# A change to a kernel

A Trainium2 kernel in raw Bass. Each change is traced through the code before it is run; then its result is given, and at the end why.

## The inputs

From the reference program:

~~~python
D_MODEL = 1024
BATCH = 1
SEQ = 1024
DEPTH = 1
DEC_BATCH = 8
DEC_SEQ = 4
PAST_LEN = 8192
PAGE_SIZE = 128
HGRN_KD = 128
HGRN_HEADS = D_MODEL // HGRN_KD
HGRN_VD = D_MODEL // HGRN_HEADS
HGRN_K = HGRN_HEADS * HGRN_KD
HGRN_V = HGRN_HEADS * HGRN_VD
CHUNK = 16
CONV_DIM = D_MODEL
CONV_WIDTH = 31
D_FF = -(-8 * D_MODEL // (3 * 256)) * 256
EPS = 1e-6
IN_SIZES = (HGRN_K, HGRN_K, HGRN_V, HGRN_V, CONV_DIM, CONV_DIM, D_MODEL, D_MODEL)
IN_COLS = sum(IN_SIZES)
IN_SPLITS = tuple(int(s) for s in np.cumsum(IN_SIZES)[:-1])
kernel_name = "hgrn2_conformer_gated_hybrid_step"
_drawn_inputs = setup_inputs
def setup_inputs(seed: int = 0) -> dict:
    key = jax.random.key(seed)
    ks = jax.random.split(key, 24)
    f32 = jnp.float32
    nrm = lambda k, shape, s: jax.random.normal(k, shape, f32) * s
    d = D_MODEL
    return {
        "x_prompt": nrm(ks[0], (BATCH, SEQ, d), 1.0),
        "x_sample": nrm(ks[1], (DEC_BATCH, DEC_SEQ, d), 1.0),
        "state_hgrn": nrm(ks[2], (DEPTH, DEC_BATCH, HGRN_HEADS, HGRN_KD, HGRN_VD), 0.5),
        "state_conv": nrm(ks[3], (DEPTH, DEC_BATCH, CONV_WIDTH - 1, CONV_DIM), 0.5),
        "c_prompt": nrm(ks[4], (BATCH, d), 1.0),
        "c_sample": nrm(ks[5], (DEC_BATCH, d), 1.0),
        "w_ada": nrm(ks[6], (DEPTH, d, 6 * d), 0.5 * d ** -0.5),
        "b_ada": nrm(ks[7], (DEPTH, 6 * d), 0.02),
        "norm_mix_w": 1.0 + nrm(ks[8], (DEPTH, d), 0.02),
        "w_in": nrm(ks[9], (DEPTH, d, IN_COLS), d ** -0.5),
        "b_in": nrm(ks[10], (DEPTH, IN_COLS), 0.02),
        "lb_logits": nrm(ks[11], (DEPTH + 1, HGRN_K), 1.0),
        "hgrn_norm_w": 1.0 + nrm(ks[12], (DEPTH, HGRN_V), 0.02),
        "conv_dw_w": nrm(ks[13], (DEPTH, CONV_WIDTH, CONV_DIM), CONV_WIDTH ** -0.5),
        "conv_dw_b": nrm(ks[14], (DEPTH, CONV_DIM), 0.02),
        "conv_ln_w": 1.0 + nrm(ks[15], (DEPTH, CONV_DIM), 0.02),
        "conv_ln_b": nrm(ks[16], (DEPTH, CONV_DIM), 0.02),
        "w_out": nrm(ks[17], (DEPTH, HGRN_V + CONV_DIM, d), (HGRN_V + CONV_DIM) ** -0.5),
        "norm_ffn_w": 1.0 + nrm(ks[18], (DEPTH, d), 0.02),
        "w_ffn_in": nrm(ks[19], (DEPTH, d, 2 * D_FF), d ** -0.5),
        "w_ffn_out": nrm(ks[20], (DEPTH, D_FF, d), D_FF ** -0.5),
        "norm_final_w": 1.0 + nrm(ks[21], (d,), 0.02),
    }
def setup_inputs(seed=0):
    import zlib
    import numpy as np
    out = dict(_drawn_inputs(seed))
    spreads = {}
    factors = {'norm_mix_w': 2.902,
     'hgrn_norm_w': 8.0,
     'conv_dw_b': 8.0,
     'conv_ln_w': 8.0,
     'conv_ln_b': 8.0,
     'norm_ffn_w': 8.0,
     'norm_final_w': 2.747}
    for name, (base, spread) in spreads.items():
        noise = np.random.default_rng([zlib.crc32(name.encode()), seed]).standard_normal(out[name].shape)
        drawn = base * np.exp(spread * noise) if base else spread * noise
        out[name] = __import__('jax').numpy.asarray(drawn.astype(out[name].dtype))
    for name, factor in factors.items():
        out[name] = (out[name] * factor).astype(out[name].dtype)
    return out
~~~

## The kernel

This version passes the check below. Parts that the changes do not touch are left out, as marked.

~~~python
import itertools
from contextlib import ExitStack
import concourse.bass as bass
from concourse import mybir
F32, F32R, I32 = mybir.dt.float32, mybir.dt.float32r, mybir.dt.int32
ACT = mybir.ActivationFunctionType
ALU = mybir.AluOpType
ds = bass.ds
P = 128
D = 1024
NJ = D // P
TP = 1024
# ... lines 13 to 15 left out
G, GW = 3, T // 3
# ... lines 17 to 24 left out
NF = FF // P
# ... lines 26 to 64 left out
R_Y = R_X2 + 2 * G
R_Y_GRP = 1 + 1 + 2 * 3
# ... lines 67 to 83 left out
TAIL0_AT = {1: 0, 3: 1, 7: 2, 8: 3, 9: 4, 10: 5, 11: 6, 12: 7}
# ... lines 85 to 91 left out
CHUNKS = tuple((c * P, min(P, GW - c * P)) for c in range((GW + P - 1) // P))
# ... lines 93 to 106 left out
class Idx:
    def __init__(self, n, i=None, per=0):
        assert per % 2 == 0
        self.n, self.i, self.per = n, i, per
    def __add__(self, m):
        return Idx(self.n + m, self.i, self.per)
    @property
    def v(self):
        return self.n if self.i is None else self.i * self.per + self.n
    @property
    def half(self):
        return self.n // 2 if self.i is None else self.i * (self.per // 2) + self.n // 2
    @property
    def par(self):
        return self.n % 2
def wait(eng, sem, value):
    if isinstance(value, int) and value <= 0:
        return
    eng.wait_ge(sem, value)
# ... lines 126 to 138 left out
def wait_apart(eng, met, sem, value):
    if isinstance(value, int):
        wait(eng, sem, value)
# ... lines 142 to 166 left out
def program(nc, x_prompt, x_sample, state_hgrn, state_conv, c_prompt, c_sample, w_ada, b_ada, norm_mix_w, w_in, b_in,
# ... lines 168 to 205 left out
    ystage = at("ystage", [P, D], F32, B1 + (2 * NF + 1) * GW * 4)
# ... lines 207 to 225 left out
    S, S0 = r("S", [P, NC, P]), r("S0", [P, NS, P])
# ... lines 227 to 298 left out
    R = [ctx.enter_context(nc.psum_tensor(f"R{i}", [P, 512], F32)) for i in range(2)]
    def sem(name):
        return ctx.enter_context(nc.semaphore(name))
# ... lines 302 to 307 left out
    fill_done, fill_evac = sem("fill_done"), two("fill_evac")
# ... lines 309 to 318 left out
    vchain, gchain = sem("vchain"), sem("gchain")
# ... lines 320 to 346 left out
    y_staged = sem("y_staged")
# ... lines 348 to 357 left out
    def zfree(tile):
        return z_free[tile.par], tile.half + 1
    def evac(fill):
        return fill_evac[fill.par], fill.half + 1
    def loaded(b):
        return w_loaded[b.par], (b.half + 1) * 16
# ... lines 364 to 395 left out
    def ybank(c, hf):
        return R[hf] if c == 0 else Z[c - 1][:, 1 + hf, :]
    def yout(c):
        return (ta, ystage, tb)[c]
    def store_last(eng, c, hf):
        c0, m = CHUNKS[c]
# ... lines 402 to 432 left out
    with ctx:
        block = ctx.enter_context(nc.Block())
        @block.sync
        def _(sp):
            def load_block(b, src, n=8):
                wait_apart(sp, met, w_split, 0 if b.i is None and b.n < 2 else (b + (-1)).v)
# ... lines 439 to 489 left out
            def store_urow(hh, fill):
                wait_apart(sp, met, *evac(fill))
# ... lines 492 to 494 left out
            def store_state(hh, fill):
                wait_apart(sp, met, *evac(fill))
                sp.dma_start(st_prompt[0, 0, ds(hh.v, 1), :, :].rearrange("o k v -> (o k) v"), S[:, NC - 1, :]) \
                    .then_inc(state_stored, 16)
            def store_s0(hh, fill):
                sp.wait_ge(*evac(fill))
                sp.dma_start(st_sample[0, :, ds(hh.v, 1), :, :].rearrange("s o k v -> k (s o) v"), S0[:, :, :]) \
                    .then_inc(s0_stored, 16)
            def load_s0(hh):
                wait(sp, s0_stored, hh.v * 16)
                sp.dma_start(S0[:, :, :], state_hgrn[0, :, ds(hh.v, 1), :, :].rearrange("s o k v -> k (s o) v")) \
                    .then_inc(s0_loaded, 16)
            def store_o(hh, fill):
                sp.wait_ge(*evac(fill))
                sp.dma_start(merged[ds(hh.v, 1), :, :].rearrange("o p t -> (o p) t"), O[:, :]).then_inc(m_stored, 16)
            def second_ada(hh, fill):
                sp.wait_ge(fill_done, fill.v + 1)
                load_ada(hh, 1)
            def next_ada(hh, fill):
                wait_apart(sp, met, *evac(fill))
                load_ada(hh + 1, 0)
            def recurrence_io(j, hh, f, before, f_before):
                if before is not None:
# ... lines 518 to 520 left out
                if hh is not None:
# ... lines 522 to 528 left out
            def body(h, t0, f, rec):
                for j in range(NT):
                    first = h.i is None and h.n == 0
                    load_block(t0 + j, win_v[:, :, ds(h.v * P + ORDER[j] * D, P)]) if not (first and j < 4) else None
                    if j == (4 if first else 1):
# ... lines 534 to 537 left out
                        wait(sp, conv_done, h.v)
# ... lines 539 to 542 left out
                    early = h.i is None and h.n < 2
# ... lines 544 to 547 left out
            def load_m(c):
                g, m = divmod(c, M2)
                if g:
                    wait(sp, m_split, c - MBUF + 1)
# ... lines 552 to 554 left out
            for j in range(NJ):
# ... lines 556 to 564 left out
                if j == 5:
                    sp.wait_ge(m_stored, 16 * (NJ - 1))
                    sp.wait_ge(centred, NJ)
                    sp.wait_ge(fill_done, rec7(N_KTS).n + 1)
# ... lines 569 to 581 left out
            def load_residual(n):
                g, half = divmod(n, 2)
                rows = slice(half * NJ // 2, (half + 1) * NJ // 2)
# ... lines 585 to 609 left out
            for n in range(G * NJ):
# ... lines 611 to 614 left out
                for part in RESIDUAL_AT.get(n, ()):
# ... lines 616 to 619 left out
                for _ in M_AT.get(n, ()):
                    c = next(ahead, None)
                    if c is not None:
# ... lines 623 to 625 left out
            def ffn_out_block(g, n, kk, i=None):
                at_j = n * P if i is None else (i * 2 + n) * P
                load_block(Idx(B_OUT[g] + 3 * n + kk, i, 0 if i is None else 6),
                           wfo_v[:, 8 * kk:8 * kk + OUT_K[kk], ds(at_j, P)], OUT_K[kk])
            def store_y(g, c):
                c0, m = CHUNKS[c]
                sp.wait_ge(*evac(Idx(R_Y + R_Y_GRP * g + 2 * c + 3)))
                sp.dma_start(y_prompt[0, g * GW + c0:g * GW + c0 + m, :], ystage[0:m, 0:D]).then_inc(y_staged, 16)
# ... lines 634 to 708 left out
            for c in range(len(CHUNKS)):
                sp.wait_ge(y_scaled[1], c + 1)
                store_last(sp, c, 1)
            sp.wait_ge(y_staged, 16 * (G - 1) * len(CHUNKS))
            for hf in range(2):
                sp.wait_ge(y_stored[hf], 16 * (len(CHUNKS) + 1))
# ... lines 715 to 719 left out
        def _(pe):
# ... lines 721 to 723 left out
            for j in range(NJ):
                last = transpose(R[0][:, j * NSEQ:(j + 1) * NSEQ], crow[:, j * P:(j + 1) * P], ident[0:NSEQ, 0:NSEQ])
            last.then_inc(p0_done, 1)
            def vectors():
                pe.wait_ge(rows_loaded, 16 * 12)
                col = 0
                for tile, n in enumerate((NVA, NVB, NDW // 2, NDW // 2)):
                    last = transpose(R[1][:, col:col + n], vrow[0:n, tile, :], ident[0:n, 0:n])
                    col += n
                last.then_inc(p0_done, 1)
            def turn_tokens(t):
                pe.wait_ge(x_loaded[t], 16)
                m = tokens(t)
                for n in range(2 * t, 2 * t + 2):
                    wait(pe, x_evac, n - 2)
# ... lines 739 to 743 left out
            def root_row(t):
                m = tokens(t)
                pe.wait_ge(rms_ready, t + 1)
                wait(pe, row_copied, t - 2)
                mm(row_bank(t), rs9[0:m, t:t + 1].to_broadcast([m, P]), ident[0:m, 0:m], start=True, stop=True) \
                    .then_inc(row_made, 1)
            def conditioning(j):
# ... lines 751 to 753 left out
                wait(pe, mod_read, j - 1)
                for sec in (SH1, SC1):
                    for kt in range(NJ):
                        group = 32 * (kt % 4)
                        last = mm(R[j % 2][group:group + 32, sec * P:(sec + 1) * P], ct[:, kt, :],
                                  ada_w[j % WADA][:, sec, kt, :], start=kt < 4, stop=kt >= 4)
                last.then_inc(ada_done, 1)
            def fold_groups(j):
                pe.wait_ge(acols_ready, j + 1)
                for sec in (SH1, SC1):
                    last = mm(R[j % 2][:, FOLD_COL + sec * 16:FOLD_COL + sec * 16 + NSEQ], acols[:, j % 2, sec, :], fold[:, :],
# ... lines 765 to 795 left out
            def hist_turn(n):
# ... lines 797 to 799 left out
                wait(pe, hist_evac, n - 1)
                m = NS // 2 * HIST
                for j in range(2):
                    for row_tile in range(2):
                        c = (2 * j + row_tile) * m
                        last = transpose(R[n % 2][:, c:c + m], hrow[:, row_tile, (2 * n + j) * P:(2 * n + j + 1) * P],
# ... lines 806 to 808 left out
            def products(b, outs, n, hi, lo, first, last_block, at_slot=None, slots=(), before_row=None):
                whi, wlo = w_hi[b.par], w_lo[b.par]
                pe.wait_ge(w_split, b.v + 1)
                for kt in range(n):
                    if before_row is not None:
# ... lines 814 to 840 left out
            def small(fill):
                if fill.i is None and fill.n < 2:
                    pe.wait_ge(hist_evac, 4)
                else:
                    pe.wait_ge(*evac(fill + (-2)))
                return R[fill.par]
# ... lines 847 to 862 left out
            def rec_fill(n, hh, fill, of):
                def ready(m):
                    pe.wait_ge(operands_ready, hh.v * NREADY + m)
                def read(m):
                    pe.wait_ge(*evac(of(m)))
# ... lines 868 to 939 left out
                elif n == N_KVS0:
                    ready(R_VBLK)
                    both = bank, small(fill + 1)
                    mm(both[0][:, :], ktok_s[0:TS, :], vblk[0:TS, :, :], start=True, stop=True).then_inc(fill_done, 1)
# ... lines 944 to 955 left out
                last.then_inc(fill_done, 1)
# ... lines 957 to 961 left out
            def body(h, t0, f, rec):
                first = h.i is None and h.n == 0
                at = [HIST_SLOT if first else 0]
                def slot():
# ... lines 966 to 968 left out
                    if rec and n is not None:
# ... lines 970 to 975 left out
            def last_slot():
# ... lines 977 to 998 left out
                last.then_inc(fill_done, 1)
            for j in range(NJ):
                z_tile(Idx(ZT + j), last_slot, LAST_AFTER, j == NJ - 1)
            def x2_fill(g, n):
# ... lines 1003 to 1009 left out
                last.then_inc(fill_done, 1)
            for n in range(G * NJ):
                g, j = divmod(n, NJ)
                pe.wait_ge(*zfree(Idx(Z_OUT + n - 2)))
                for kk in range(2):
                    fill = X2_BESIDE.get(g, {}).get(j) if kk == 1 else None
                    products(Idx(Z_OUT + 2 * n + kk), [Z[n % 2][:, 0, 0:GW]], NJ,
                             lambda kt, _: m_hi[kk][:, kt, group(g)], lambda kt, _: m_lo[kk][:, kt, group(g)],
                             kk == 0, kk == 1, lambda: x2_fill(g - 1, fill), () if fill is None else (5,),
                             (lambda kt: pe.wait_ge(m_split, M2 * g + NJ * kk + kt + 1)) if j == 0 else None)
            def tail_fill(g, n):
                fill = R_Y + R_Y_GRP * g
# ... lines 1022 to 1028 left out
                else:
                    if n == 2:
                        pe.wait_ge(*evac(Idx(fill + 1)))
                    (c0, m), hf = CHUNKS[(n - 2) // 2], n % 2
                    for j in range(4):
                        last = tr(bank[0:m, j * P:(j + 1) * P], x2[:, 4 * hf + j, g * GW + c0:g * GW + c0 + m], P)
                last.then_inc(fill_done, 1)
            def in_tile(f, x2_beside=None):
                t = Idx(T_FFN + f.n, f.i, f.per)
                pe.wait_ge(*zfree(t + (-2)))
                for kk in range(2):
                    products(Idx(B_FFN + 2 * f.n + kk, f.i, 2 * f.per), [Z[t.par][:, kk, 0:GW]], NJ,
                             lambda kt, _: h2_hi[:, kt, group(0)], lambda kt, _: h2_lo[:, kt, group(0)], True, True)
                    if kk == 1 and x2_beside is not None:
                        x2_fill(G - 1, x2_beside)
            pe.wait_ge(h2_ready, NJ)
            for f in range(PEELED0):
                in_tile(Idx(f), X2_AT.get(f))
# ... lines 1047 to 1049 left out
            def ffn_out(g, n, i=None, beside=None, slots=()):
                per = 0 if i is None else 2
# ... lines 1052 to 1054 left out
                if g == 1 and i is None and n < 2:
# ... lines 1056 to 1084 left out
            for p in range(NF):
# ... lines 1086 to 1107 left out
                if p in TAIL0_AT:
                    tail_fill(0, TAIL0_AT[p])
# ... lines 1110 to 1121 left out
            def turn(j):
                pe.wait_ge(*zfree(Idx(T_LAST + j)))
                if j == 0:
                    pe.wait_ge(wdiag_ready, 1)
                    for n in range(2):
                        pe.wait_ge(*evac(Idx(R_Y + R_Y_GRP * (G - 1) - 1 - n)))
                for c, (c0, m) in enumerate(CHUNKS):
# ... lines 1129 to 1132 left out
            for n in range(NJ):
                fills, turns = TAIL1_AT.get(n, ()), iter(TURN_AT.get(n, ()))
# ... lines 1135 to 1141 left out
            for c, (c0, m) in enumerate(CHUNKS):
# ... lines 1143 to 1145 left out
            for c in (0, 2, 1):
                c0, m = CHUNKS[c]
# ... lines 1148 to 1150 left out
        def _(dve):
# ... lines 1152 to 1159 left out
            first_evac(0, ct[:, :, 0:NSEQ], R[0][:, 0:NJ * NSEQ].rearrange("p (j s) -> p j s", s=NSEQ))
# ... lines 1161 to 1186 left out
            def condition(j):
                dve.wait_ge(folded, j + 1)
                made = R[j % 2][:, FOLD_COL:FOLD_COL + 32].rearrange("p (s n) -> p s n", n=16)[:, :, 0:NSEQ]
# ... lines 1190 to 1195 left out
            for t in range(NC + 1):
# ... lines 1197 to 1202 left out
                if t == 3:
                    first_evac(1, vec[:, :], R[1][:, 0:NVEC])
            for t in range(NC - 1, NC + 1):
                copy_row(t)
            def scale_prompt(j):
                st.settle()
                for half in HALF_PROMPT:
                    st.tell(V.scalar_tensor_tensor(hbuf[j % 3][:, half], xt[:, j, half], am[:, j, 0:1], rsrow[:, half],
                                                   ALU.mult, ALU.mult), h_full, 2 * j + 1 + HALF_PROMPT.index(half))
            def prompt_low(j):
                for n, half in enumerate(HALF_PROMPT):
                    dve.wait_ge(h_hi_ready, 2 * j + n + 1)
                    ins = V.scalar_tensor_tensor(h_lo[:, j, half], hbuf[j % 3][:, half], mod[:, SH1 * NJ + j, 0:1],
                                                 h_hi[:, j, half].bitcast(F32), ALU.add, ALU.subtract)
# ... lines 1217 to 1260 left out
            def rec_evac(n, hh, fill):
                bank = R[fill.par]
                done = evac(fill)
# ... lines 1264 to 1267 left out
                if n == N_DG:
                    wait_apart(dve, met, fill_done, fill.v + 1)
                else:
                    dve.wait_ge(fill_done, fill.v + 1)
# ... lines 1272 to 1280 left out
                elif n == N_MISC:
                    if not (hh.i is None and hh.n == 0):
                        wait(dve, u_stored, hh.v * 32)
# ... lines 1284 to 1316 left out
                elif n in (N_KV0, N_KV1):
                    if n == N_KV1:
                        wait(dve, state_stored, hh.v * 16)
# ... lines 1320 to 1343 left out
                elif n in (N_OT0, N_OT1):
                    if n == N_OT0:
                        wait(dve, m_stored, hh.v * 16)
# ... lines 1347 to 1372 left out
            def samples_terms(h):
                dve.wait_ge(hist_loaded, (h.v + 1) * 16)
                wait(dve, gate_ready, h.v)
# ... lines 1376 to 1393 left out
            def channel_sum(h):
                y = at_head(yb, h.v - 1)
                st.settle()
                if h.i is None and h.n == 1:
# ... lines 1398 to 1420 left out
            def body(h, t0, fl, rec):
                taps = iter(range(TAPS))
                hh = h + (-1)
                first = h.i is None and h.n == 0
                samples_at, taps_at = (SAMPLE_SLOT0, TAP_SLOT0) if first else (SAMPLE_SLOT, TAP_SLOT)
                for j in range(NT):
# ... lines 1427 to 1430 left out
                    for s in range(SLOTS):
                        slot = SLOTS * j + s
                        n = fill_in_slot(slot)
                        if n == 0 and rec and h.i is None:
                            dve.wait_ge(masks_ready, 1)
                        if rec and n is not None:
# ... lines 1437 to 1441 left out
                        if first and HIST_SLOT <= slot < HIST_SLOT + 4:
                            n = slot - HIST_SLOT
                            dve.wait_ge(hist_turned, n + 1)
                            st.tell(V.tensor_copy(ht[:, 2 * n:2 * n + 2, :].rearrange("p j w -> p (j w)"),
                                                  R[n % 2][:, 0:2 * NS * HIST]), hist_evac, n + 1)
# ... lines 1447 to 1450 left out
                        if slot >= taps_at:
                            if h.i is None and slot == taps_at:
# ... lines 1453 to 1495 left out
            for n, (kind, m) in enumerate(LAST):
                fill = Idx(REC7 + n)
                bank = R[fill.par]
                if n in LOW_AT:
                    low(Idx(ZT + 1 + LOW_AT.index(n)))
                if kind == "rec":
# ... lines 1502 to 1506 left out
                    for j in (next(to_centre, None),):
                        if j is not None:
                            centre(j)
                    if m >= N_LV:
                        for j in (next(to_add, None),):
                            if j is not None:
                                add_square(j - 1)
                else:
                    dve.wait_ge(fill_done, fill.n + 1)
                if kind == "mu":
                    t0, w = ROW_PARTS[m]
                    st.tell(V.tensor_scalar(murow[:, t0:t0 + w], bank[:, 0:w], 1.0 / D, None, ALU.mult),
                            *evac(fill))
# ... lines 1520 to 1522 left out
                elif kind == "lnss":
                    st.do(V.tensor_scalar(ms9[:, 0:NC], bank[:, 0:NC], 1.0 / D, EPS, ALU.mult, ALU.add))
                    st.tell(V.tensor_scalar(ms9[0:TS, NC:NC + 1], bank[0:TS, NC:NC + 1], 1.0 / D, EPS, ALU.mult,
                                            ALU.add), *evac(fill))
                elif kind == "lnr":
                    t0, w = ROW_PARTS[m]
                    st.tell(V.tensor_copy(ysum[:, t0:t0 + w], bank[:, 0:w]), *evac(fill))
                scales_now, silus_now = after.get((kind, m), (0, 0))
# ... lines 1531 to 1564 left out
            def mean_squares(bank, parts, div, fill):
                dve.wait_ge(fill_done, fill + 1)
                for n, (m, cols) in enumerate(parts):
                    ins = V.tensor_scalar(ms9[0:m, cols], bank[0:m, cols], 1.0 / div, EPS, ALU.mult, ALU.add)
                    st.do(ins) if n < len(parts) - 1 else st.tell(ins, *evac(Idx(fill)))
            THREE = ((P, slice(0, 2)), (GW - 2 * P, slice(2, 3)))
            def x2_evac(g, n):
                fill = R_X2 + 2 * g + n
                if n == 0:
                    mean_squares(R[fill % 2], THREE, D, fill)
                    return
                dve.wait_ge(fill_done, fill + 1)
                st.tell(V.tensor_copy(ysum[:, group(g)], R[fill % 2][:, 0:GW]), *evac(Idx(fill)))
# ... lines 1578 to 1582 left out
            for n in range(G * NJ):
# ... lines 1584 to 1588 left out
                for c in M_AT.get(n, ()):
                    merged_low(c)
                low(Idx(Z_OUT + 2 * n + 3))
                if j in X2_BESIDE.get(g, {}):
# ... lines 1593 to 1603 left out
            def tail_evac(g, n, half=None):
                fill = R_Y + R_Y_GRP * g + n
                if n == 0:
                    mean_squares(R[fill % 2], THREE, D, fill)
                    return
                dve.wait_ge(fill_done, fill + 1)
                if n == 1:
                    for j in half:
                        x = x2[:, j, g * GW:(g + 1) * GW]
                        ins = V.scalar_tensor_tensor(x, x, vec[:, V_FIN + j:V_FIN + j + 1], R[fill % 2][:, 0:GW],
                                                     ALU.mult, ALU.mult)
                        st.do(ins) if j < NJ - 1 else st.tell(ins, *evac(Idx(fill)))
                    return
                c, hf = (n - 2) // 2, n % 2
                m = CHUNKS[c][1]
                if hf == 0:
                    wait(dve, y_staged, 16 * (len(CHUNKS) * g + c))
                st.tell(V.tensor_copy(ystage[0:m, hf * 512:(hf + 1) * 512], R[fill % 2][0:m, :]), *evac(Idx(fill)))
# ... lines 1622 to 1656 left out
            def ffn_out(g, n, i=None, final=False, beside=None):
                per = 0 if i is None else 2
                j = Idx(n, i, per)
                b = Idx(B_OUT[g] + 3 * n, i, 3 * per)
                t = Idx(T_OUT[g] + n, i, per)
                for kk in range(3):
                    if not (final and 3 * n + kk + 2 >= 3 * NJ):
                        low(b + (kk + 2), OUT_K[(kk + 2) % 3])
                if beside is not None:
                    beside()
                dve.wait_ge(block_done, (b + 2).v + 1)
                if g and i is None and n == 0:
                    dve.wait_ge(x2_back[g - 1], 16)
                a, e = g * GW, (g + 1) * GW
                x = x2[:, ds(j.v, 1), a:e].rearrange("p o t -> p (o t)")
                todo = gated_add(x, x, Z[t.par][:, 0, 0:GW], G2, j.v, a, e)
                for m, make in enumerate(todo):
                    if m == len(todo) - 1:
                        st.settle()
                        st.tell(make(), *zfree(t))
                    else:
                        st.do(make())
                count = j.v + NJ * g + 1
                if g == G - 1 and i is None and n == NJ - 1:
                    return
                dve.wait_ge(x3_squared, count)
                st.tell(V.tensor_tensor(ysum[:, 0:GW], ysum[:, 0:GW], tb[:, n % 2 * GW:(n % 2 + 1) * GW], ALU.add),
                        x3_summed, count)
            def t_low(n):
                dve.wait_ge(t_hi_ready, n + 1)
                if n == 1:
                    dve.wait_ge(t_ready, 4)
                if n < 3:
                    rows, cols = t_slices(n)
                    st.do(V.tensor_tensor(h2_lo[:, rows, cols], t_sum[:, rows, cols], h2_hi[:, rows, cols].bitcast(F32),
                                          ALU.subtract))
                    return
                for kt in range(KH):
                    ins = V.tensor_tensor(t4_lo[kt][:, :], t4_sum[kt][:, :], t4_hi[kt][:, :].bitcast(F32), ALU.subtract)
                    st.do(ins) if kt < KH - 1 else st.tell(ins, t_split, 1)
            def q_sum(p, n):
                own = raw[p % 2]
                out, x, y, op = (("s1", "a21", "a22", ALU.add), ("s2", "s1", "a11", ALU.subtract),
                                 ("s3", "a11", "a21", ALU.subtract), ("s4", "a12", "s2", ALU.subtract))[n]
                for q in (("a21", "a22"), ("a11",), (), ("a12",))[n]:
                    dve.wait_ge(*raw_in(p, q))
                if p and n < 2:
                    dve.wait_ge(*done(p - 1, P_S2 if n else P_S1))
                st.settle()
                st.tell(V.tensor_tensor(own[out][:, :, :], own[x][:, :, :], own[y][:, :, :], op), q_summed, 4 * p + n + 1)
            def q_low(p, pos):
                dve.wait_ge(q_hi_ready, PRODUCTS * p + pos + 1)
                if p and pos == P_A22:
                    dve.wait_ge(*done(p - 1, P_A22))
                st.tell(V.tensor_tensor(q_lo[p % 2][pos][:, :, :], raw[p % 2][OPERAND[pos]][:, :, :],
                                        q_hi[pos][:, :, :].bitcast(F32), ALU.subtract), *low_ready(p, pos))
            def prepare_first():
                for n in range(4):
                    q_sum(0, n)
                st.settle()
                for pos in range(4):
                    q_low(0, pos)
            for n in range(NJ):
                def between():
                    for m in T_LOW_AT.get(n, ()):
                        t_low(m)
                    if n == NJ - 1:
                        prepare_first()
                ffn_out(0, n, None, True, between)
            def out2(p):
                c = gated2[p % 2]
                dve.wait_ge(sig_made, 2 * p + 2)
                st.settle()
                st.do(V.tensor_tensor(c, p5_copy, c, ALU.mult))
                st.settle()
                st.tell(V.tensor_tensor(c, c, s3_sum, ALU.mult), a2_made, p + 1)
            def hidden1_low(p):
                dve.wait_ge(a_hi_ready, NF + p + 1)
                st.tell(V.tensor_tensor(act_lo[:, p, :], gated1, act_hi[:, p, :].bitcast(F32), ALU.subtract),
                        a_ready, NF + p + 1)
            def tail_step(p):
# ... lines 1738 to 1746 stand in the diff
                if p:
                    out2(p - 1)
                    hidden1_low(p - 1)
                q_low(p, P_A12)
                dve.wait_ge(bank_copied, 2 * p + 1)
                dve.wait_ge(*done(p, P_S2))
                st.tell(V.tensor_tensor(p1_sum[p % 2], pair_bank(p, P_S2), p1_sum[p % 2], ALU.add), *read(p, C_S2))
                q_low(p, P_S4)
                if p == 2:
                    tail_recip(0)
                q_low(p, P_A22)
                if more:
                    q_sum(p + 1, 0)
                    q_sum(p + 1, 1)
                dve.wait_ge(bank_copied, 2 * p + 2)
                dve.wait_ge(*done(p, P_S3))
                st.settle()
                st.tell(V.tensor_tensor(s3_sum, pair_bank(p, P_S3), p1_sum[p % 2], ALU.add), *read(p, C_S3))
                st.settle()
                st.do(V.tensor_tensor(s3_sum, s3_sum, p5_copy, ALU.add))
                if more:
                    q_sum(p + 1, 2)
                if more:
                    st.settle()
                    q_low(p + 1, P_A11)
                    q_sum(p + 1, 3)
                    st.settle()
                    q_low(p + 1, P_S2)
                tail_step(p)
                dve.wait_ge(sig_made, 2 * p + 1)
                st.settle()
                st.tell(V.tensor_tensor(gated1, gated1, pair_bank(p, P_A12), ALU.mult), *read(p, C_T1))
                dve.wait_ge(*done(p, P_S4))
                if p > 1:
                    dve.wait_ge(a2_stored[p % 2], 16 * (p // 2))
                st.tell(V.tensor_tensor(gated2[p % 2], pair_bank(p, P_S4), p1_sum[p % 2], ALU.add), *read(p, C_G2))
                if more:
                    q_low(p + 1, P_S1)
                else:
                    low(Idx(B_OUT[1]))
                dve.wait_ge(*done(p, P_A22))
                st.tell(V.tensor_tensor(p1_sum[p % 2], pair_bank(p, P_A22), p1_sum[p % 2], ALU.add), *read(p, C_U1))
                st.settle()
                st.tell(V.tensor_tensor(gated1, gated1, p1_sum[p % 2], ALU.mult), a1_made, p + 1)
                if more:
                    q_low(p + 1, P_S3)
            low(Idx(B_OUT[1] + 1))
            out2(NF - 1)
            hidden1_low(NF - 1)
            st.restart()
            def hidden2_low(c):
                for f in BACK_AT[c]:
                    dve.wait_ge(a_hi_ready, 2 * NF + f + 1)
                    st.tell(V.tensor_tensor(act2_lo[:, f, :], act2_raw[:, f, :], act2_hi[:, f, :].bitcast(F32),
                                            ALU.subtract), a_ready, 2 * NF + f + 1)
            for n in range(NJ):
                def between():
                    hidden2_low(n)
                    ins = V.tensor_scalar(wdiag[:, n, :], ident[:, :], vec[:, V_FIN + n:V_FIN + n + 1], None, ALU.mult)
                    st.do(ins) if n < NJ - 1 else st.tell(ins, wdiag_ready, 1)
                ffn_out(1, n, None, False, between)
            st.restart()
            for n in range(NJ):
                def between():
                    for m in TAIL1_AT.get(n, ()):
                        tail_evac(1, m, range(NJ))
                        if m == 0:
                            clear_sums()
                ffn_out(2, n, None, True, between)
                if n == 0:
                    tail_recip(1)
            tail_recip(G - 1)
            st.settle()
            dve.wait_ge(y_turned, NJ)
            dve.wait_ge(y_staged, 16 * (G - 1) * len(CHUNKS))
            for c, (c0, m) in enumerate(CHUNKS):
                V.tensor_scalar(yout(c)[0:m, 512:1024], ybank(c, 1)[0:m, :], rs9[0:m, c:c + 1], None, ALU.mult) \
                    .then_inc(y_scaled[1], 1)
        @block.scalar
        def _(act):
            A = nc.scalar.activation
            def hi(b, n=8):
                act.wait_ge(*loaded(b))
                if not (b.i is None and b.n < 2):
                    act.wait_ge(block_done, (b + (-1)).v)
                A(w_hi[b.par][:, 0:n, :], w_raw[b.par][:, 0:n, :], ACT.Copy).then_inc(w_hi_ready, 1)
# ... lines 1833 to 1839 left out
            def groups_out(j):
                act.wait_ge(ada_done, j + 1)
                A(acols[:, j % 2, :, :].rearrange("p s n -> p (s n)"), R[j % 2][:, 0:2 * P], ACT.Copy).then_inc(acols_ready, 1)
            for t in range(NC + 1):
                m = tokens(t)
                act.wait_ge(x_loaded[t], 16)
                wait(act, x_squared, t)
# ... lines 1847 to 1851 left out
            for j in range(NJ):
                for n, half in enumerate(HALF_PROMPT):
                    act.wait_ge(h_full, 2 * j + n + 1)
                    A(h_hi[:, j, half], hbuf[j % 3][:, half], ACT.Identity, bias=mod[:, SH1 * NJ + j, 0:1]) \
# ... lines 1856 to 1863 left out
            def tile_read(kind, h, t, before):
                if not (t.i is None and t.n < 0):
                    act.wait_ge(block_done, t.v + 1)
                z, bias = z3(t.par), column(V_BIN + kind * NJ, h.v)
                if kind == SB:
                    wait(act, gate_ready, h.v)
                    A(g3(tb[:, :]), z, ACT.Sigmoid, bias=bias).then_inc(zfree(t)[0], 1)
                elif kind == SV:
                    if before is not None:
                        act.wait_ge(fill_done, (before + N_MISC).v + 1)
# ... lines 1874 to 1886 left out
            def spread(hh, fill):
                act.wait_ge(*evac(fill))
                for p in range(0, P, BAND):
                    last = A(att[p:p + BAND, :, p:p + BAND], attc[p:p + BAND, :, :], ACT.Copy)
                last.then_inc(att_ready, 1)
            def fill_read(n, hh, fill):
                bank = R[fill.par]
                left, count = evac(fill)
                act.wait_ge(fill_done, fill.v + 1)
                if n in (N_VT0, N_VT1, N_KT0, N_KT1):
                    out, c = (vtok, 4 * (n - N_VT0)) if n < N_LV else (ktok, 4 * (n - N_KT0))
                    A(out[:, c:c + 4, :], bank[:, :].rearrange("p (c n) -> p c n", c=4), ACT.Copy).then_inc(left, 1)
# ... lines 1899 to 1904 left out
                A(out[:, c:c + m, :], bank[:, 0:m * P].rearrange("p (c n) -> p c n", c=m), ACT.Copy).then_inc(left, 1)
# ... lines 1906 to 1914 left out
            def body(h, t0, f, rec):
                for j in range(NT):
                    if not (h.i is None and h.n == 0 and j == 0):
# ... lines 1918 to 1933 left out
            def gate_b(n):
# ... lines 1935 to 1938 left out
                wait(act, gb_stored[n % 2], 16 * (n // 2))
                A(g3(tab[n % 2][:, :]), z3(t.par), ACT.Sigmoid, bias=column(V_BIN + SGB * NJ, n)) \
                    .then_inc(zfree(t)[0], 1)
            def ln_square(j):
                act.wait_ge(centred, j + 1)
                wait(act, ln_added, j - 2)
                if j == 1:
                    act.wait_ge(*evac(rec7(N_LV)))
                A((v, f)[j % 2][:, :] if j else ysum[:, :], yb[:, j, :], ACT.Square).then_inc(ln_squared, 1)
            def ln_apply(n):
                j, cols = n % NJ, group(n // NJ)
                act.wait_ge(ln_scaled, n + 1)
                wait(act, ln_done, n - 5)
                A(ln_temp(n), yb[:, j, cols], ACT.Sigmoid, bias=vec[:, V_LNB + j:V_LNB + j + 1]).then_inc(ln_sig, 1)
            def merged_hi(c):
                g, m = divmod(c, M2)
                if c == 0:
                    act.wait_ge(*evac(rec7(N_OT2)))
# ... lines 1957 to 1964 left out
                A(m_h, raw, ACT.Copy).then_inc(m_hi_ready, 1)
# ... lines 1966 to 2004 left out
                    for c in range(NJ):
                        merged_hi(c)
            hi(Idx(Z_OUT + 1))
            gate_b(NJ - 1)
            for c in range(NJ, M2):
                merged_hi(c)
            for n in range(G * NJ):
                hi(Idx(Z_OUT + 2 * n + 2))
                for c in M_AT.get(n, ()):
                    merged_hi(c)
                hi(Idx(Z_OUT + 2 * n + 3))
                act.wait_ge(*zfree(Idx(Z_OUT + n)))
                if n == 0:
                    for i in range(2):
                        act.wait_ge(gb_stored[i], 16 * NJ // 2)
                wait(act, x2_summed, n - 1)
                A(tab[n % 2][:, 0:GW], x2[:, n % NJ, group(n // NJ)], ACT.Square).then_inc(x2_squared, 1)
            def tail_root(g):
                act.wait_ge(*evac(Idx(R_Y + R_Y_GRP * g)))
                root(((P, slice(0, 2)), (GW - 2 * P, slice(2, 3))), y_root)
            def in_tile(f):
                t = Idx(T_FFN + f.n, f.i, f.per)
                b = Idx(B_FFN + 2 * f.n, f.i, 2 * f.per)
                sg, a = (buf[:, f.par * GW:(f.par + 1) * GW] for buf in (ta, tb))
                hi(b + 2)
                A(sg, Z[t.par][:, 0, 0:GW], ACT.Sigmoid).then_inc(g_sig, 1)
                hi(b + 3)
                act.wait_ge(*zfree(t))
                A(at_hidden(act_hi, f), a, ACT.Copy).then_inc(a_hi_ready, 1)
            act.wait_ge(x2_summed, G * NJ - 1)
            with act.Fori(0, NF // 2) as i:
                for n in range(2):
                    in_tile(Idx(n, i, 2))
            def ffn_out(g, n, final=False, beside=None):
                b, t = Idx(B_OUT[g] + 3 * n), Idx(T_OUT[g] + n)
                for kk in range(3):
                    if not (final and 3 * n + kk + 2 >= 3 * NJ):
                        hi(b + (kk + 2), OUT_K[(kk + 2) % 3])
                if beside is not None:
                    beside()
                act.wait_ge(*zfree(t))
                if g == 1 and n == 1:
                    act.wait_ge(a2_stored[0], 16 * NF // 2)
                if g == 1 and n == 0:
                    act.wait_ge(a_ready, 2 * NF)
                A(tb[:, n % 2 * GW:(n % 2 + 1) * GW], x2[:, n, g * GW:(g + 1) * GW], ACT.Square).then_inc(x3_squared, 1)
            def t_high(n):
                act.wait_ge(t_ready, max(n + 1, 2))
                if n < 3:
                    rows, cols = t_slices(n)
                    A(h2_hi[:, rows, cols], t_sum[:, rows, cols], ACT.Copy).then_inc(t_hi_ready, 1)
                    return
                for kt in range(KH):
                    last = A(t4_hi[kt][:, :], t4_sum[kt][:, :], ACT.Copy)
                last.then_inc(t_hi_ready, 1)
            def q_high(p, pos):
                q = OPERAND[pos]
                if q in ("s1", "s2", "s3", "s4"):
                    act.wait_ge(q_summed, 4 * p + int(q[1]))
                else:
                    act.wait_ge(*raw_in(p, q))
                if p:
                    act.wait_ge(*done(p - 1, pos))
                A(q_hi[pos][:, :, :], raw[p % 2][q][:, :, :], ACT.Copy).then_inc(q_hi_ready, 1)
            def prepare_first():
                q_high(0, P_A11)
                q_high(0, P_S2)
                act.wait_ge(block_done, B_OUT[1] - 1)
                for pos in (P_S1, P_S3, P_A12):
                    q_high(0, pos)
            for n in range(NJ):
                def between():
                    for m in T_HI_AT.get(n, ()):
                        t_high(m)
                    if n == NJ - 1:
                        prepare_first()
                ffn_out(0, n, True, between)
            def hidden1_high(p):
                act.wait_ge(a1_made, p + 1)
                A(act_hi[:, p, :], gated1, ACT.Copy).then_inc(a_hi_ready, 1)
# ... lines 2085 to 2090 stand in the diff
                    hidden1_high(p - 1)
                act.wait_ge(*done(p, P_A11))
                A(p1_sum[p % 2], pair_bank(p, P_A11), ACT.Copy).then_inc(bank_copied, 1)
                if p == 0:
                    act.wait_ge(block_done, B_OUT[1])
                q_high(p, P_S4)
                q_high(p, P_A22)
                act.wait_ge(*done(p, P_S1))
                if p:
                    act.wait_ge(a2_made, p)
                A(p5_copy, pair_bank(p, P_S1), ACT.Copy).then_inc(bank_copied, 1)
# ... lines 2102 to 2107 stand in the diff
                else:
                    act.wait_ge(x3_summed, NJ)
                A(gated1, pair_bank(p, P_A12), ACT.Sigmoid).then_inc(sig_made, 1)
                if more:
                    q_high(p + 1, P_S1)
                    q_high(p + 1, P_S3)
                else:
                    act.wait_ge(*done(p, P_S3))
                    hi(Idx(B_OUT[1]))
                sig2(p)
                if more:
                    q_high(p + 1, P_A12)
                if p == 1:
                    tail_root(0)
            act.wait_ge(*done(NF - 1, P_A22))
            hi(Idx(B_OUT[1] + 1))
            hidden1_high(NF - 1)
            for n in range(NJ):
                def between():
                    act.wait_ge(act2_back[n], 32)
                    for f in BACK_AT[n]:
                        A(act2_hi[:, f, :], act2_raw[:, f, :], ACT.Copy).then_inc(a_hi_ready, 1)
                ffn_out(1, n, False, between)
            for n in range(NJ):
                ffn_out(2, n, True, (lambda: tail_root(1)) if n == 0 else None)
                if n == NJ - 2:
                    A(rs9[:, 3:4], eps[:, :], ACT.Sqrt)
            act.wait_ge(y_summed, 1)
            A(rs9[:, 0:2], Z[0][:, 0, 0:2], ACT.Sqrt, bias=eps[:, :], scale=1.0 / D)
            A(rs9[0:GW - 2 * P, 2:3], Z[0][0:GW - 2 * P, 0, 2:3], ACT.Sqrt, bias=eps[0:GW - 2 * P, :], scale=1.0 / D) \
                .then_inc(y_root, 1)
            act.wait_ge(y_recip, G)
            act.wait_ge(y_turned, NJ)
            act.wait_ge(y_staged, 16 * (G - 1) * len(CHUNKS))
            for c, (c0, m) in enumerate(CHUNKS):
                A(yout(c)[0:m, 0:512], ybank(c, 0)[0:m, :], ACT.Identity, scale=rs9[0:m, c:c + 1]) \
                    .then_inc(y_scaled[0], 1)
                act.wait_ge(y_scaled[0], c + 1)
                store_last(act, c, 0)
        @block.gpsimd
        def _(pool):
            Q = nc.gpsimd
            st = Steps(pool, gchain, met)
            def low(b):
                pool.wait_ge(w_hi_ready, b.v + 1)
                st.tell(Q.tensor_tensor(w_lo[b.par][:, :, :], w_raw[b.par][:, :, :], w_hi[b.par][:, :, :].bitcast(F32),
                                        ALU.subtract), w_split, b.v + 1)
            st.tell(Q.memset(ones[:, :], 1.0), const_ready, 1)
            st.do(Q.memset(ct[:, :, :], 0.0))
            st.do(Q.memset(eps[:, :], EPS))
            st.do(Q.memset(mhalf[:, :], -0.5))
            st.do(Q.memset(ident[:, :], 0.0))
            st.settle()
            st.tell(Q.affine_select(out=ident[:, :], in_=ident[:, :], compare_op=ALU.not_equal, fill=1.0, base=0,
                                    pattern=[[-1, P]], channel_multiplier=1), const_ready, 2)
            st.do(Q.memset(fold[:, :], 0.0))
            st.do(Q.memset(fold2[:, :, :], 0.0))
            for row in range(0, P - 32, 32):
                st.settle()
                st.do(Q.affine_select(out=fold[:, :], in_=fold[:, :], compare_op=ALU.not_equal, fill=1.0, base=-row,
                                      pattern=[[-1, NSEQ]], channel_multiplier=1))
            for row in range(0, P, 32):
                own = fold2[:, row // 64, :]
                st.settle()
                st.do(Q.affine_select(out=own, in_=own, compare_op=ALU.not_equal, fill=1.0, base=-row,
                                      pattern=[[-1, NSEQ]], channel_multiplier=1))
            st.settle()
            st.tell(Q.affine_select(out=fold[:, :], in_=fold[:, :], compare_op=ALU.not_equal, fill=1.0, base=32 - P,
                                    pattern=[[-1, NSEQ]], channel_multiplier=1), const_ready, 3)
            for t in range(NC + 1):
                m = tokens(t)
                if t == 6:
                    for b in range(2):
                        low(Idx(b))
                pool.wait_ge(x_squared, t + 1)
                st.do(Q.tensor_scalar(ms9[0:m, t:t + 1], ms9[0:m, t:t + 1], 1.0 / D, EPS, ALU.mult, ALU.add))
                st.settle()
                st.tell(Q.tensor_tensor(rs9[0:m, t:t + 1], ms9[0:m, t:t + 1], mhalf[0:m, t:t + 1], ALU.pow),
                        rms_ready, t + 1)
            pool.wait_ge(row_copied, NC + 1)
# ... lines 2188 to 2250 left out
            pool.wait_ge(*evac(Idx(REC7 + LAST_AT[("lnss", 0)])))
# ... lines 2252 to 2260 left out
            def root(g):
                pool.wait_ge(*evac(Idx(R_X2 + 2 * g)))
# ... lines 2263 to 2265 left out
            for g in range(G):
# ... lines 2267 to 2269 left out
                pool.wait_ge(*evac(Idx(R_X2 + 2 * g + 1)))
# ... lines 2271 to 2335 left out
~~~

## The check

Each version is built for the chip and then run in the instruction-level simulator with its race detector on. The run must end, and the outputs must be finite and agree with the reference within bounds. A version can fail by a data race, a semaphore race, a deadlock, NaN or inf, wrong values, a read of memory that it has not written, or a refusal by the build. The simulator fills memory that was never written with NaN and refuses most reads of bytes that still belong to an earlier tile.

## Change 1, to the kernel above

~~~diff
--- before.py
+++ after.py
@@ -1738,9 +1738,8 @@
                 n = TAIL0_AT.get(p)
                 for j in SCALE0_AT.get(p, ()):
                     tail_evac(0, 1, (j,))
-                if n is not None and n != 1:
-                    tail_evac(0, n)
                 if n == 0:
+                    tail_evac(0, 0)
                     clear_sums()
             for p in range(NF):
                 more = p + 1 < NF
@@ -2085,6 +2084,13 @@
             def sig2(p):
                 act.wait_ge(*read(p, C_G2))
                 A(p5_copy, gated2[p % 2], ACT.Sigmoid).then_inc(sig_made, 1)
+            def tail_copy(g, n):
+                c, half, fill = (n - 2) // 2, n % 2, R_Y + R_Y_GRP * g + n
+                m = CHUNKS[c][1]
+                if half == 0:
+                    wait(act, y_staged, 16 * (len(CHUNKS) * g + c))
+                act.wait_ge(fill_done, fill + 1)
+                A(ystage[0:m, half * 512:(half + 1) * 512], R[fill % 2][0:m, :], ACT.Copy).then_inc(*evac(Idx(fill)))
             for p in range(NF):
                 more = p + 1 < NF
                 if p:
@@ -2102,6 +2108,8 @@
                 if more:
                     q_high(p + 1, P_A11)
                     q_high(p + 1, P_S2)
+                if TAIL0_AT.get(p, 0) > 1:
+                    tail_copy(0, TAIL0_AT[p])
                 act.wait_ge(*done(p, P_A12))
                 if p:
                     act.wait_ge(a_ready, NF + p)
~~~

### Trace

1. The diff by hunk.
- Hunk 1 (DVE `tail_step`): removes `tail_evac(0, n)` for n = 2..7; n = 0 is still called, now under `if n == 0`. Gone from DVE: the waits on `fill_done` and `y_staged`, the `tensor_copy` from `R[fill % 2]` into `ystage`, and the `st.tell` on `fill_evac`.
- Hunk 2 (ACT): defines `tail_copy`, with the same two waits, an ACT Copy from `R[fill % 2][0:m, :]` into `ystage`, and `.then_inc(*evac(Idx(fill)))`.
- Hunk 3 (ACT p loop): calls `tail_copy(0, TAIL0_AT[p])` for p = 8..12, and p = 7.

2. Trips. `TAIL0_AT` gives p=7→n=2, 8→3, 9→4, 10→5, 11→6, 12→7. Write F = `R_Y` (g = 0). Then fill = F+n, (c, half) = (0,0), (0,1), (1,0), (1,1), (2,0), (2,1), and the `y_staged` waits are 0, 16, 32. These match `tail_evac`: `(n - 2) // 2, n % 2`. `R_Y_GRP` = 8 covers n = 0..7.

3. Operands. ACT reads PSUM fp32 `[m, 512]` and writes SBUF fp32. `fill_read` does PSUM copies on ACT, and the Trainium skill, PSUM — Partial Sum Buffer, lists ScalarE as a reader of any dtype. The operands are legal.

4. The increment amount. `evac` returns `fill_evac[fill.par], fill.half + 1`: a semaphore and the cumulative target. DVE hands that pair to `st.tell(ins, sem, value)`, where the value reads as the count reached, as in `x3_summed, count` and `q_summed, 4 * p + n + 1`, which rise by one per call. The body of `Steps.tell` is left out. Every ACT use printed separates the two: `left, count = evac(fill)` then `.then_inc(left, 1)`, and `.then_inc(zfree(t)[0], 1)`. The new line calls `then_inc(fill_evac[par], half + 1)`, whose second argument is the amount added.

5. Size of that amount. `R_Y = R_X2 + 2 * G` with G = 3, so F ≥ 6 and for n = 2 the amount is at least (8 // 2) + 1 = 5; `R_X2` follows all recurrence fills of the eight heads, so it is far larger. Let k = (F+2) // 2. Before the n = 2 copy the semaphore of that parity stands at k, since fill F was evacuated. It should move to k+1. It moves to 2k+1. The other parity jumps likewise at n = 3. Whether the builder refuses an amount above 1 on an activation, the Trainium skill does not say beyond compute increments being 1; the verdict does not rest on it.

6. Waits that the jump meets. Same parity as n = 2: fill F+4 needs k+2, F+6 needs k+3. Both are ≤ 2k+1, as k ≥ 4. `store_y(g, c)` waits `evac(Idx(R_Y + R_Y_GRP * g + 2 * c + 3))`: n = 3 for c = 0, n = 5 for c = 1, n = 7 for c = 2. With m = (F+3) // 2, the n = 3 copy takes that semaphore from m to 2m+1. The c = 0 wait (m+1) is met correctly, jumped over. The c = 1 wait (m+2) and the c = 2 wait (m+3) are then already met, before copies n = 4..7 have run.

7. Consequence on SP. `store_y(0, 1)` reads `ystage[0:m, 0:D]` with no order to the ACT copies n = 4, 5. It may read chunk 0's data, or overlap the writes. Its position in SP's stream is left out. If it issues early, `y_staged` reaches 32 early, and ACT's wait for 16 can be met by increments mixed from two DMAs in flight, the hazard the Trainium skill, DMA: Bandwidth & Descriptors, warns of for a shared semaphore. All group 1 waits on `fill_evac` (`tail_root(1)`, `store_y(1, c)`, `turn`'s waits among them) are met early too.

8. Which comes first? After n = 2, PE's fill n = 4 reuses the bank; its guard is left out, but the target k+1 is met only by the n = 2 copy itself, so that access is ordered by completion. The same holds for `store_y(0, 0)`. These waits see a value that steps past their target in one increment; the semaphore history no longer ties later targets to their intended incrementer. The first memory conflict is `store_y(0, 1)` against the ACT write of `ystage` at n = 4: ACT waits `y_staged` ≥ 16 only, which the c = 0 store supplies.

9. Deadlock? PE issues `tail_fill(0, TAIL0_AT[p])` at a left-out point in trip p; ACT waits for it before `done(p, P_A12)`. Inflated counts only loosen PE's and SP's waits. A cycle cannot be shown from the printed lines.

10. Other engines on R. DVE's n = 1 reads of `R[(F+1) % 2]` finish before PE's `evac(Idx(fill + 1))` wait at n = 2, so no bank collision is added there.

11. Weighing. The over-increment is certain on every schedule. Its effect is waits on `fill_evac` met by the wrong increment, and from it an unordered DMA read of `ystage` against ACT writes. The c = 1 wait passes on an increment that does happen before it, so the semaphore itself is consistently ordered; what lacks order is the memory access. Forecast: a data race on `ystage`, with a semaphore race or a build refusal as the runners-up.

Verdict before the run: it fails with a data race (chance of passing: 3 in 100).

### Result

The version failed with a data race.

~~~text
RaceCondition: Single-core race (core 0)
WRITE(ms9_82) without proper synchronization with prior op READ(ms9_82) which is Activation instruction #1024, but this WRITE is only synchronized with Activation instructions through #1023.
Prior Instruction I-17737 : ACT Activation wait:S[fill_evac1]>=111 out=[dt.float32@rs9_83_set:[[9, 128], [1, 2]]] in=[dt.float32@ms9_82_set:[[9, 128], [1, 2]], 0, 1, 0] func=ActivationFunctionType.Sqrt 
Current Instruction I-15519 : DVE TensorScalarPtr wait:S[fill_done]>=222 out=[dt.float32@ms9_82_set:[[9, 128], [1, 2]]] in=[dt.float32@R1_set:[[512, 128], [1, 2]], 0.0009765625, 0.000001] op0=AluOpType.mult reverse0=False op1=AluOpType.add reverse1=False apply_transpose=False is_tensor_scalar_addr=False is_scalar_tensor_tensor=False is_tensor_tensor_scan=False negate_second_output=False  update:S[vchain]++1
~~~

## Trying a fix

Steps 4 to 7 found it. Both message lines concern fill 221: ACT's `tail_root(1)` waits for 111, while DVE's `mean_squares`, after `fill_done` 222, still writes `ms9`. At fill 215, `tail_copy` adds 108 to 107. Each copy must add exactly one.

~~~diff
--- before.py
+++ after.py
@@ -2091,5 +2091,5 @@
                     wait(act, y_staged, 16 * (len(CHUNKS) * g + c))
                 act.wait_ge(fill_done, fill + 1)
-                A(ystage[0:m, half * 512:(half + 1) * 512], R[fill % 2][0:m, :], ACT.Copy).then_inc(*evac(Idx(fill)))
+                A(ystage[0:m, half * 512:(half + 1) * 512], R[fill % 2][0:m, :], ACT.Copy).then_inc(evac(Idx(fill))[0], 1)
             for p in range(NF):
                 more = p + 1 < NF
~~~

Each copy now raises its parity by one, so 111 is reached only by DVE's evacuation of fill 221, and `tail_root(1)` and every `store_y` wait for their own fills. The copies stay on ACT. Exact counts hold PE and SP back again, so a cycle through left-out lines could appear; ACT's `y_staged` waits are the likeliest place. One trip usually separates consecutive copies, which makes a deadlock unlikely. Chance of passing: 88 in 100.

The patched version passed the check.

The run confirms that one added count per copy removes the reported race and, in the simulator, brings no deadlock; the patched version was not run on a chip. The patch cures the fault and gives up nothing of the change: the copies of group 0 stay on ACT. No other printed `then_inc` takes the pair from `evac`, so no further printed place needs mending.

## Why change 1 failed

`evac` returns a semaphore and a cumulative target, while `.then_inc` takes the amount to add. The rule comes from the code: `.then_inc(left, 1)`. Before the change only DVE's own `mean_squares` brought the count to `tail_root(1)`'s target.

The Trainium skill, Trainium Architecture — The Big Picture, states that engines synchronize only through semaphores, so on a chip too this wait would not hold ACT's read behind DVE's write, and ACT could root stale `ms9` values (not run).

The trace in hindsight. Steps 4 and 5 decided it; with `R_Y` = 213, k = 107 and 2k+1 = 215. Step 7 listed `tail_root(1)` as met early but did not follow it to `ms9`.

Step 8 is false in "The first memory conflict is `store_y(0, 1)`": the first reported pair is ACT's read and DVE's write of `ms9`. Step 11 repeats it as "a data race on `ystage`". Both rested on SP's position, which step 7 had called left out. The run points against that race: ACT's n = 6 copy waits for `y_staged` ≥ 32, a count that needs at least two issued stores, and precedes `tail_root(1)`. So the n = 4 and 5 writes had run and a second `store_y` had been issued before the report, and neither was flagged. Step 7's "with no order to the ACT copies n = 4, 5" is unsupported for the same reason; the lines that place the store are left out. Steps 4 and 9 also rested on left-out lines.

Settled: the build accepted an amount above 1, and the patched version ends without deadlock in the simulator.

To carry over. When a producer moves from a helper that takes a (semaphore, target count) pair to a raw `then_inc`, check that the second argument is the amount to add. If the count overshoots, follow every later wait on that semaphore to the buffer it guards, and rank first those whose lines are printed.
